# A change to a kernel

A Trainium2 kernel in Tile. Each change is traced through the code before it is run; then its result is given, and at the end why.

## The inputs

From the reference program:

~~~python
D_MODEL = 2048
BATCH = 1
SEQ = 1024
DEPTH = 1
HEAD_DIM = 128
N_Q_HEADS = 8
N_KV_HEADS = 2
GQA_GROUP = N_Q_HEADS // N_KV_HEADS
ATTN_WIDTH = N_Q_HEADS * HEAD_DIM
KV_WIDTH = N_KV_HEADS * HEAD_DIM
WINDOW = 128
BLOCK = 128
SPAN = BLOCK + 2 * WINDOW
N_BUCKETS = 32
MAX_DISTANCE = 128
POOL_SIZES = (2, 4, 8, 16)
N_POOL_GROUPS = len(POOL_SIZES)
POOL_WIDTH = D_MODEL // 2
POOL_GROUP_WIDTH = POOL_WIDTH // N_POOL_GROUPS
SPLIT_WIDTHS = (ATTN_WIDTH, KV_WIDTH, KV_WIDTH, ATTN_WIDTH, POOL_WIDTH, POOL_WIDTH)
SPLIT_POINTS = tuple(int(s) for s in np.cumsum(SPLIT_WIDTHS)[:-1])
IN_WIDTH = int(sum(SPLIT_WIDTHS))
N_BRANCHES = 2
EPS = 1e-6
NEG_INF = -1e30
kernel_name = "hybrid_swa_pool_gated_encoder"
_drawn_inputs = setup_inputs
def setup_inputs(seed: int = 0) -> dict:
    key = jax.random.key(seed)
    ks = jax.random.split(key, 18)
    D = D_MODEL
    nrm = lambda k, shape, s: jax.random.normal(k, shape, jnp.float32) * s
    return {
        "x": nrm(ks[0], (BATCH, SEQ, D), 1.0),
        "c": nrm(ks[1], (BATCH, D), 1.0),
        "rel_bias_table": nrm(ks[2], (N_BUCKETS, N_Q_HEADS), 0.5),
        "w_ada": nrm(ks[3], (DEPTH, D, 3 * D), 0.1 * D ** -0.5),
        "b_ada": nrm(ks[4], (DEPTH, 3 * D), 0.02),
        "pre_norm_g": 1.0 + nrm(ks[5], (DEPTH, D), 0.05),
        "post_norm_g": 1.0 + nrm(ks[6], (DEPTH, D), 0.05),
        "w_in": nrm(ks[7], (DEPTH, D, IN_WIDTH), D ** -0.5),
        "attn_sink": nrm(ks[8], (DEPTH, N_Q_HEADS), 0.5),
        "w_pool_group": nrm(ks[9], (DEPTH, N_POOL_GROUPS, POOL_GROUP_WIDTH, POOL_GROUP_WIDTH),
                            POOL_GROUP_WIDTH ** -0.5),
        "pool_scale": 1.0 + nrm(ks[10], (DEPTH, POOL_WIDTH), 0.1),
        "w_branch_attn": nrm(ks[11], (DEPTH, ATTN_WIDTH, D), ATTN_WIDTH ** -0.5),
        "w_branch_pool": nrm(ks[12], (DEPTH, POOL_WIDTH, D), POOL_WIDTH ** -0.5),
        "w_merge": nrm(ks[13], (DEPTH, D, N_BRANCHES * D), D ** -0.5),
        "b_merge": nrm(ks[14], (DEPTH, N_BRANCHES * D), 0.02),
        "w_out": nrm(ks[15], (DEPTH, D, D), D ** -0.5),
    }
def setup_inputs(seed=0):
    import zlib
    import numpy as np
    out = dict(_drawn_inputs(seed))
    spreads = {}
    factors = {'rel_bias_table': 8.0,
     'b_ada': 2.788,
     'pre_norm_g': 8.0,
     'post_norm_g': 8.0,
     'attn_sink': 8.0,
     'pool_scale': 8.0,
     'w_branch_attn': 5.722,
     'b_merge': 37.48}
    for name, (base, spread) in spreads.items():
        noise = np.random.default_rng([zlib.crc32(name.encode()), seed]).standard_normal(out[name].shape)
        drawn = base * np.exp(spread * noise) if base else spread * noise
        out[name] = __import__('jax').numpy.asarray(drawn.astype(out[name].dtype))
    for name, factor in factors.items():
        out[name] = (out[name] * factor).astype(out[name].dtype)
    return out
~~~

## The kernel

This version passes the check below. Parts that the changes do not touch are left out, as marked.

~~~python
import math
from collections import deque
from functools import partial
from contextlib import ExitStack, contextmanager
import numpy as np
import concourse.bass as bass
import concourse.tile as tile
from concourse import mybir
from concourse.masks import make_identity
from concourse._compat import with_exitstack
F32 = mybir.dt.float32
F32R = mybir.dt.float32r
AF = mybir.ActivationFunctionType
ALU = mybir.AluOpType
AX = mybir.AxisListType
PSUM = bass.MemoryType.PSUM
DRAM = bass.MemoryType.DRAM
P = 128
S = 1024
D = 2048
KT = D // P
NH = 8
# ... lines 23 to 25 left out
LINE = 512
# ... lines 27 to 32 left out
SEEDED = ("z0", "z1")
MOVING = ("B11", "T3", "T2", "B21", "T4", "T1", "B22")
@with_exitstack
def encoder_layer(ctx: ExitStack, tc: tile.TileContext, x, c, table, w_ada, b_ada, pre_g,
# ... lines 37 to 43 left out
    def pool(name, bufs=1, **kw):
        return tc.tile_pool(name=name, bufs=bufs, reuse_waits="tile", **kw)
    const = ctx.enter_context(pool("const"))
    big = ctx.enter_context(pool("big", 56))
    wp = ctx.enter_context(pool("wpool"))
    dram = ctx.enter_context(tc.tile_pool(name="dram", bufs=1, space=DRAM))
    psum = ctx.enter_context(tc.tile_pool(name="psum", bufs=4, space=PSUM))
    cnt, pairs_ = [0], [0]
    def uid(s):
        cnt[0] += 1
        return f"{s}_{cnt[0]}"
# ... lines 55 to 57 left out
        return big.tile(list(shape), dt, tag="big", name=uid(name))
    def f32(ap):
        return ap.bitcast(F32)
    def keep(ins):
        return tc.keep_in_program_order(ins)
    def split(hi, lo, src, pin=False):
# ... lines 64 to 68 left out
    def add(o, a, b, eng=None):
# ... lines 70 to 73 left out
    store = nc.sync.dma_start
    ident = const.tile([P, P], F32, name="ident")
# ... lines 76 to 79 left out
    cols = const.tile([P, 104], F32, name="cols")
# ... lines 81 to 88 left out
    line_d = dram.tile([NH, LINE], F32, name="line_d")
# ... lines 90 to 110 left out
    def fill_op(op, js, h1, h2, t2, now=3):
        def b11(j):
            put(op, "B11", j, h1[j][0])
            sub(h1[j][0], t2[j], h1[j][0])
        def b21(j):
            put(op, "B21", j, h2[j][0])
            sub(h2[j][0], h2[j][0], t2[j])
        groups = [b11] + [lambda j, n=n, s=s: put(op, n, j, s(j)) for n, s in
                          (("T3", lambda j: h1[j][0]), ("T2", lambda j: t2[j]))] + [b21] + \
            [lambda j, n=n, s=s: put(op, n, j, s(j)) for n, s in
             (("T4", lambda j: h2[j][0]), ("T1", lambda j: h1[j][1]), ("B22", lambda j: h2[j][1]))]
        def fill():
            for j in js:
                groups[0](j)
            groups.pop(0)
        for _ in range(now):
            fill()
        fills.extend([fill] * len(groups))
    def load_raws(w, n0, rows, js, pin=False):
# ... lines 130 to 139 left out
    def rows_apart(w, js, kh):
        r0 = (kh * len(js) + js[0]) * P
        return w[r0:r0 + len(js) * P].rearrange("(k p) n -> p k n", p=P)
    def rows_in_turn(part):
        def rows(w, js, kh):
            r0 = (part * 8 + 2 * js[0]) * P
            return w[r0:r0 + 2 * len(js) * P].rearrange("(k h p) n -> h p k n", h=2, p=P)[kh]
        return rows
    def load_parts(ev, part):
        parts = {}
        for blk in ("22", "21", "11", "12"):
            parts[blk] = ev.tile([P, 512], F32, tag="ev", name=uid("part"))
            load(parts[blk], part(blk))
        return parts
    def strassen(w, n0, rows, js, op, ev, finish, part=None, raws=None, given=(), bias=None, factor=None, ahead=False):
        nj = len(js)
        raws = raws or load_raws(w, n0, rows, js)
        a11, a21, a12, a22 = (raws[kh][:, :, nt * P:(nt + 1) * P] for kh in range(2) for nt in range(2))
        parts = load_parts(ev, part) if callable(part) else part
# ... lines 159 to 169 left out
        def new(name):
            return ev.tile([P, 512], F32, tag="ev", name=uid(name))
        def read(name, blk, ps):
            t = new(name)
            if bias and name == "u2":
                nc.scalar.activation(t, ps, AF.Identity, bias=bias[blk])
                add(t, t, parts[blk])
                return t
            if part is None or name == "u2":
                nc.scalar.activation(t, ps, AF.Copy)
# ... lines 180 to 182 left out
            elif part is not None:
                add(t, ps, parts[blk])
            return t
        def add_all(t, ps, blk):
            nc.vector.scalar_tensor_tensor(t, ps, bias[blk], parts[blk], op0=ALU.add, op1=ALU.add)
# ... lines 188 to 195 left out
        def first_weights():
# ... lines 197 to 203 left out
            add(a21, a21, a22)
            sub(a11, a21, a11)
            yield prep(a11)
        def times(blk):
            if bias:
                nc.vector.tensor_tensor(parts[blk], parts[blk], factor[:, int(blk[1]) - 1], ALU.mult)
        wts = first_weights()
        pairs_[0] += 1
        bx, bz, bv = bank("mm", "X"), bank(SEEDED[pairs_[0] % 2], "Z"), bank("mm", "V")
# ... lines 213 to 215 left out
        nc.scalar.activation(bz, bx, AF.Copy)
# ... lines 217 to 235 left out
        nc.scalar.activation(u4, bz, AF.Copy)
        add(p7, p7, u4)
# ... lines 238 to 243 left out
    def block(d, n0):
        def at(blk):
            r0 = n0 + (P if blk[0] == "2" else 0)
            s0 = 512 if blk[1] == "2" else 0
            return d[r0:r0 + P, s0:s0 + 512]
        return at
    def to_dram(dst, gate=False):
        def finish(blk, ps, addend, res):
            if ps is not None and addend is None:
                nc.scalar.activation(res, ps, AF.Copy)
            elif ps is not None:
                add(res, ps, addend)
            if gate:
                nc.scalar.activation(res, res, AF.Silu)
            store(dst(blk), res)
        return finish
    late, fills = [], deque()
    def flush():
        if late:
            next(late.pop())
# ... lines 264 to 276 left out
        late.append(gen)
    def weight_of(n0):
        return (w_in, n0) if n0 < NIN else (w_merge, n0 - NIN)
    mid = ExitStack()
    xa = mid.enter_context(pool("xa", 5))
    xa2 = mid.enter_context(pool("xa2"))
    ramp = ExitStack()
    rp = ramp.enter_context(pool("ramp"))
    ev_ctx = ExitStack()
# ... lines 286 to 298 stand in the diff
    ones = xa2.tile([P, P], F32, name="ones")
    nc.gpsimd.memset(ones, 1.0)
    b1 = xa2.tile([P, 4], F32, name="b1")
    shz = xa2.tile([P, 4, 32], F32, name="shz")
# ... lines 303 to 325 stand in the diff
        for q in qs:
            xts[si, q] = slot("xt", F32)
            keep(load(xts[si, q], x[si * P:(si + 1) * P, q * 512:(q + 1) * 512]))
    def fetch_halves(h):
        for si in range(4):
            if h == 0:
                xts[si, 0] = slot("xt", F32)
            keep(load(xts[si, 0][:, h * 256:(h + 1) * 256], x[si * P:(si + 1) * P, h * 256:(h + 1) * 256]))
    def claim_turned(ks):
        for k in ks:
            for s in range(2):
                if k % 4 == 3:
                    xT[k, s] = rp.tile([P, 512], F32, name=f"xT{k}_{s}")
# ... lines 339 to 342 left out
    def square_of(si, q, by_vector, to=None):
        xt = xts[si, q]
        to = xt if to is None else to
        if by_vector:
            keep(nc.vector.scalar_tensor_tensor(to, xt, 1.0, xt, op0=ALU.mult, op1=ALU.mult,
                                                accum_out=ssq_x[:, si, q:q + 1]))
        else:
            keep(nc.scalar.activation(to, xt, AF.Square, accum_out=ssq_x[:, si, q:q + 1]))
# ... lines 351 to 357 left out
    held = {(i, nt): xa.tile([P, 2, 512], F32, tag="xa", name=uid("held")) for i in range(2) for nt in "12"}
    def factors():
        t = ep.tile([P, 2, NB], F32, name="rms")
        keep(nc.vector.tensor_reduce(t[:, 0], ssq_x, op=ALU.add, axis=AX.X))
        keep(nc.scalar.activation(t[:, 1], t[:, 0], AF.Sqrt, bias=eps_t, scale=1.0 / D))
        keep(nc.vector.reciprocal(rstd, t[:, 1]))
    diags = []
    def factor_diagonals():
        for s in range(2):
            diags.append(ev.tile([P, 512], F32, tag="ev", name=uid("diag")))
            for m in range(4):
                at, factor = diags[s][:, m * P:(m + 1) * P], rstd[:, 4 * s + m:4 * s + m + 1]
                if m % 2:
                    keep(nc.scalar.activation(at, ident, AF.Copy, scale=factor))
                else:
                    keep(nc.vector.tensor_scalar(at, ident, factor, None, op0=ALU.mult))
    def spread_factors():
        for s, tag in enumerate(SEEDED):
            ps = bank(tag, "RB")
            keep(nc.tensor.matmul(ps, ones, diags[s], start=True, stop=True))
            keep(nc.scalar.activation(rb[:, s], ps, AF.Copy))
    def scale_row(si):
        keep(nc.scalar.activation(xts[si, 1], xts[si, 1], AF.Copy, scale=rstd[:, si:si + 1]))
    def turn_part(s, ks, tags):
        for k, tag in zip(ks, tags):
            tbanks[s, k] = bank(tag, "XT")
        for m in range(4):
            for k in ks:
                keep(nc.tensor.transpose(tbanks[s, k][:, m * P:(m + 1) * P],
                                         xts[4 * s + m, k // 4][:, k % 4 * P:(k % 4 + 1) * P], ident))
    def take_turned(s, k, by_vector):
        if by_vector:
            keep(nc.vector.tensor_copy(xT[k, s], tbanks[s, k]))
        else:
            keep(nc.scalar.activation(xT[k, s], tbanks[s, k], AF.Copy))
    def ada_tile(j, q):
        at = xa.tile([P, 2, 4, P], F32, tag="xa", name=uid("ada"))
        for kk in range(2):
            r0 = (2 * q + kk) * P
            keep(load(at[:, kk].rearrange("p (g h) n -> p g (h n)", g=2),
                      w_ada[r0:r0 + P, 0:2 * D].rearrange("p (g n) -> p g n", g=2)[:, :, j * 256:(j + 1) * 256]))
        return at
# ... lines 400 to 410 stand in the diff
            if q == 0:
                st_["pv"] = bank("at", "GEMV")
            pv = st_["pv"][:, 0:n * P]
            for kc in range(4 * q, 4 * q + 4):
                g = kc % 4 * 32
                keep(nc.tensor.matmul(pv[g:g + 32, :], vec[:, kc, :], tile_of(kc), start=kc < 4,
                                      stop=kc >= kcs - 4, tile_position=(0, g)))
            if 4 * q + 4 == kcs:
                st_["acc"] = xa2.tile([P, 4, P], F32, tag="acc", name=uid("acc"), bufs=2)
                keep(nc.scalar.activation(st_["acc"][:, 0:n], pv.rearrange("p (g n) -> p g n", g=n), AF.Copy))
        return [partial(step, q) for q in range(kcs // 4)] + [lambda: then(sum_columns(st_["acc"], n))]
    def scale_columns(j, pm):
        for kh in range(2):
            k = 2 * j + kh
            keep(nc.vector.tensor_scalar(modc[:, 1, kh, j:j + 1], pm[:, kh:kh + 1], b1[:, k:k + 1],
                                         cols[:, 48 + k:49 + k], op0=ALU.add, op1=ALU.mult))
    def shift_columns(pm):
        keep(nc.vector.tensor_tensor(modc[:, 0, :, 0:2], pm.rearrange("p (j h) -> p h j", h=2),
                                     cols[:, 16:20].rearrange("p (j h) -> p h j", h=2), ALU.add))
        keep(nc.vector.tensor_copy(shz[:, :, 0].rearrange("p (j h) -> p h j", h=2), modc[:, 0, :, 0:2]))
    def fetch_scales(j):
        tiles = []
        for m in range(KT // 2):
            tiles.append(slot("ada", F32, (P, 2, 256)))
            keep(load(tiles[m], w_ada[2 * m * P:(2 * m + 2) * P, D + j * 256:D + (j + 1) * 256]
# ... lines 436 to 443 left out
    def mod_columns(j, pm):
        tc.keep_in_program_order(nc.vector.tensor_tensor(
            modc[:, :, :, j], pm.rearrange("p (g h) -> p g h", g=2),
            cols[:, 16:48].rearrange("p (g k) -> p g k", g=2)[:, :, 2 * j:2 * j + 2], ALU.add))
        keep(nc.vector.scalar_tensor_tensor(modc[:, 1, :, j], modc[:, 1, :, j], 1.0,
                                            cols[:, 48 + 2 * j:50 + 2 * j], op0=ALU.add, op1=ALU.mult))
    def ada_slots(j, kcs=range(KT)):
        tiles = []
        for kc in kcs:
            tiles.append(slot("ada", F32, (P, 4, P)))
            load(tiles[-1].rearrange("p (g h) n -> p g (h n)", g=2),
                 w_ada[kc * P:(kc + 1) * P, 0:2 * D].rearrange("p (g n) -> p g n", g=2)
                 [:, :, j * 256:(j + 1) * 256])
        return tiles
    def modulation(j, tile_of, pin=False, apart=False):
        st_ = {}
        def step(q, between=None):
# ... lines 461 to 463 left out
            for kc in range(4 * q, 4 * q + 4):
                g = kc % 4 * 32
                ins = nc.tensor.matmul(pv[g:g + 32, :], scz[:, kc, :], tile_of(kc), start=kc < 4,
                                       stop=kc >= 12, tile_position=(0, g))
                if pin:
                    tc.keep_in_program_order(ins)
            if q == 3:
                acc = xa2.tile([P, 4, P], F32, tag="acc", name=uid("acc"), bufs=2)
                tc.keep_in_program_order(
                    nc.scalar.activation(acc, pv.rearrange("p (g n) -> p g n", g=4), AF.Copy))
                if between:
                    between()
                st_["acc"] = acc
                if not apart:
                    columns()
        def columns():
            mod_columns(j, sum_columns(st_["acc"]))
        return [partial(step, q) for q in range(4)] + [columns]
    def weigh(acc, t, kc):
        if kc == 0:
            ins = nc.vector.tensor_scalar(acc, t, sc[:, 0:1], None, op0=ALU.mult)
        else:
            ins = nc.vector.scalar_tensor_tensor(acc, t, sc[:, kc:kc + 1], acc,
                                                 op0=ALU.mult, op1=ALU.add)
        tc.keep_in_program_order(ins)
    def ada_sums(j):
        st_ = {}
        def load_(q):
            st_[q] = xa.tile([P, 2, 4, P], F32, tag="xa", name=uid("ada"))
            for kk in range(2):
                r0 = (2 * q + kk) * P
                keep(load(st_[q][:, kk].rearrange("p (g h) n -> p g (h n)", g=2),
                          w_ada[r0:r0 + P, 0:2 * D].rearrange("p (g n) -> p g n", g=2)
                          [:, :, j * 256:(j + 1) * 256]))
        def sum_(q):
            if q == 0:
                if j == 6:
                    accs["both"] = gp.tile([P, 1024], F32, tag="acc", name=uid("acc"), bufs=2)
                accs[j] = (xa2.tile([P, 512], F32, tag="acc", name=uid("acc"), bufs=2) if j < 6 else
                           accs["both"][:, (j - 6) * 512:(j - 5) * 512])
            at = st_.pop(q)
# ... lines 505 to 507 left out
    def modulate(eng, t, k, to=None):
        j, kh = k // 2, k % 2
        if eng is nc.scalar:
            return eng.activation(t if to is None else to, t, AF.Identity, scale=modc[:, 1, kh, j:j + 1], bias=modc[:, 0, kh, j:j + 1])
        return eng.tensor_scalar(t, t, modc[:, 1, kh, j:j + 1], modc[:, 0, kh, j:j + 1],
                                 op0=ALU.mult, op1=ALU.add)
    op = new_op()
    PAIRS = (NIN + 2 * D) // 256
# ... lines 516 to 537 left out
        for name, src in (("T3", b11), ("T4", b21), ("T1", b12), ("B22", b22)):
            put(op, name, j, src)
    right = {}
    def raw_operands(j, s, turned=False):
        for kh, name in enumerate(("B11", "B21") if s == 0 else ("B12", "B22")):
# ... lines 543 to 545 left out
            keep(nc.scalar.activation(hi, src, AF.Copy, scale=a))
            keep(nc.vector.scalar_tensor_tensor(lo, src, a, f32(hi), op0=ALU.mult, op1=ALU.subtract))
    def block_of(j, kh, s):
        return xT[2 * j + kh, s]
    def scale_turned(kh, s):
        for j in range(2):
            keep(nc.vector.scalar_tensor_tensor(block_of(j, kh, s), block_of(j, kh, s), modc[:, 1, kh, j:j + 1],
                                                rb[:, s], op0=ALU.mult, op1=ALU.mult))
# ... lines 554 to 556 left out
    def sums_unshifted():
# ... lines 558 to 561 left out
        for j in range(2):
            keep(nc.scalar.activation(op["T1"][j][0], block_of(j, 0, 1), AF.Copy))
# ... lines 564 to 570 left out
    def sums_over():
        for j in range(2):
            keep(sub(block_of(j, 0, 1), block_of(j, 1, 0), t2[j]))
            keep(nc.scalar.activation(op["T4"][j][0], block_of(j, 0, 1), AF.Copy))
# ... lines 575 to 578 left out
    def put_shifted(name, src_of, shift_of):
        for j in range(2):
            keep(nc.scalar.activation(op[name][j][0], src_of(j), AF.Identity, bias=shift_of(j)))
        for j in range(2):
            hi, lo = op[name][j]
            keep(nc.vector.scalar_tensor_tensor(lo, src_of(j), shift_of(j), f32(hi), op0=ALU.add, op1=ALU.subtract))
# ... lines 585 to 590 left out
    A = range(AHEAD_PAIRS)
    bias_of = {}
    def ramp_gen(js, i, parts, last, **kw):
        w, n0 = weight_of(RAMP_ORDER[i])
        dst = block(part_d, RAMP_ORDER[i]) if last else block(ramp_d[i], 0)
        return strassen(w, n0, rows_in_turn(0), js, op, ev, to_dram(dst), parts, raws.pop(0), ahead=True, **kw)
# ... lines 597 to 605 left out
    pc = bank(SEEDED[1], "pc")
    keep(nc.tensor.transpose(pc[:, 0:16], crow, ident[0:16, 0:16]))
# ... lines 608 to 637 left out
    def wide_weights(i, j, by_vector=False):
        hi, lo = (wp.tile([P, 2, 256], F32R, tag=t, name=uid(t), bufs=4) for t in ("whi", "wlo"))
        src = wide[i // 2, j][:, :, i % 2 * 256:i % 2 * 256 + 256]
        weights0[i, j] = hi, lo
        if by_vector:
            keep(nc.vector.tensor_copy(hi, src))
        else:
            keep(nc.scalar.activation(hi, src, AF.Copy))
        return partial(low_weights, lo, src, hi)
# ... lines 647 to 649 left out
    def plain_block(i, blk, j, tag=None, part=range(6)):
        nt, s = int(blk[0]) - 1, int(blk[1]) - 1
        whi, wlo = weights0[i, j]
        mov = (op["B11"][j], op["B21"][j]) if s == 0 else (right[j], op["B22"][j])
        if tag:
            opened[i, blk] = bank(tag, "PB")
        for n in part:
            kh, w, m = ((0, whi, 0), (1, whi, 0), (0, wlo, 0), (1, wlo, 0), (0, whi, 1), (1, whi, 1))[n]
            keep(nc.tensor.matmul(opened[i, blk], w[:, kh, nt * P:(nt + 1) * P], mov[kh][m], start=j == n == 0,
                                  stop=j == 1 and n == 5, skip_group_check=True))
    def hold(i, blk):
        keep(nc.scalar.activation(held[i, blk[0]][:, int(blk[1]) - 1], opened.pop((i, blk)), AF.Copy))
    def store_held():
        for (i, nt), t in held.items():
            r0 = (int(nt) - 1) * P
            keep(store(ramp_d[i][r0:r0 + P, :], t.rearrange("p a n -> p (a n)")))
    def put_by(i, blk):
        t = ev.tile([P, 512], F32, tag="ev", name=uid("c"))
        keep(nc.scalar.activation(t, opened.pop((i, blk)), AF.Copy))
        nc.gpsimd.dma_start(block(ramp_d[i], 0)(blk), t)
    def warm(n):
        b = bank("at", "WARM")
        for _ in range(n):
            keep(nc.tensor.matmul(b[:, 0:P], ident, ident, start=True, stop=True))
# ... lines 674 to 686 left out
    def turn_next(tags, by_vector=False):
        s, ks = rounds.popleft()
        turn_part(s, ks, tags)
        return [partial(take_turned, s, k, by_vector) for k in ks]
    def whole_block(i, blk):
        plain_block(i, blk, 0, "sc" if blk[1] == "1" else "mm")
        plain_block(i, blk, 1)
    g = row_sums(scz, scales[0], partial(scale_columns, 0), 2)
    g[0]()
    g[1]()
# ... lines 697 to 713 stand in the diff
    raw_operands(0, 1, True)
    for k in range(2):
        take_turned(1, k, k == 1)
    PAIR = (("12", "mm"), ("22", "mm"))
    for blk, tag in PAIR:
        plain_block(0, blk, 0, tag, range(2))
    for blk, _ in PAIR:
        plain_block(0, blk, 0, None, range(2, 6))
    turn_part(1, (2, 3), ("at", "at"))
    turn_part(0, (2, 3), SEEDED)
    for n in (1, 0):
        for k in (2, 3):
            take_turned(n, k, k == 3)
    wide_weights(1, 0)()
    for si in range(2):
        square_of(si, 0, si % 2 == 1)
# ... lines 730 to 735 stand in the diff
    raw_operands(1, 1)
# ... lines 737 to 743 stand in the diff
    plain_block(0, "11", 1)
    hold(0, "11")
    plain_block(0, "21", 1)
    hold(0, "21")
    norm_row(1)
    plain_block(0, "12", 1)
    hold(0, "12")
    wide_weights(2, 0)()
    norm_row(2)
    plain_block(0, "22", 1)
    hold(0, "22")
    plain_block(1, "11", 1)
    hold(1, "11")
    norm_row(3)
    plain_block(1, "21", 1)
    hold(1, "21")
    wide_weights(2, 1)()
# ... lines 761 to 779 left out
    low = [wide_weights(3, j) for j in range(2)]
# ... lines 781 to 783 left out
    for step in low:
# ... lines 785 to 809 left out
    keep(add(*(raws[0][kh][:, :, nt * P:(nt + 1) * P] for kh, nt in ((0, 1), (0, 1), (1, 1)))))
    keep(sub(*(raws[0][0][:, :, nt * P:(nt + 1) * P] for nt in (0, 1, 0))))
    dif = xa2.tile([P, 2], F32, name="dif")
# ... lines 813 to 831 left out
    late_sums = {5: group2[:1], 7: group2[1:4], 8: group2[4:], 17: group3[:4], 19: group3[4:],
                 11: (fetch_lines,), 24: (bias_rows,),
                 26: (lambda: keep(nc.vector.tensor_scalar(nsink_t, sink_t, -1.0, None, op0=ALU.mult)),)}
    side = deque((lambda n=n: [step() for step in late_sums.get(n, ())]) for n in range(27))
    parts = {}
    def get_parts(i, ev):
        parts[i] = load_parts(ev, block(ramp_d[i], 0))
# ... lines 839 to 842 left out
    def fetch_again(half):
# ... lines 844 to 849 left out
        def then(pm):
            t = xa2.tile([P, 4], F32, name=uid("bias"))
            keep(nc.vector.tensor_copy(t, pm))
# ... lines 853 to 856 left out
    for n, i in enumerate(range(AHEAD_PAIRS, RAMP)):
# ... lines 858 to 861 left out
        if i == RAMP - 1:
            at.append((4, partial(get_parts, SECOND[0], ev)))
# ... lines 864 to 893 left out
    ev = ev_ctx.enter_context(pool("ev1a", 6, side="right"))
# ... lines 895 to 942 left out
                gacc[q] = gp.tile([P, 1024], F32, tag="acc", name=uid("gacc"), bufs=2)
# ... lines 944 to 955 left out
        for k, src in enumerate((b_ada[0, 2 * D:3 * D], post_g[0])):
# ... lines 957 to 960 left out
        for n, src in enumerate(srcs):
# ... lines 962 to 969 left out
    def late_rows():
        pm = sum_rows("PMR", [accs[j] for j in range(4, 8)])
        gsum["m"] = xa.tile([P, 1024], F32, tag="xa", name="msum")[:, 0:512]
        nc.scalar.activation(gsum["m"], pm, AF.Copy)
    def late_columns():
        pt = bank("at", "PMT")
# ... lines 976 to 1017 left out
    ev = ev_ctx.enter_context(pool("ev1b", 6, side="right"))
# ... lines 1019 to 1028 left out
    def turn_x(si, q, xt):
        pt = bank("sc")
# ... lines 1031 to 1035 left out
    held = {}
# ... lines 1037 to 1056 left out
    ev = ev_ctx.enter_context(pool("ev2", 7, side="right"))
# ... lines 1058 to 1070 left out
    with pool("attn") as ap:
# ... lines 1072 to 1092 left out
        qraw, q, bt, g, pr, pv, opened = {}, {}, {}, {}, {}, {}, []
        LAG_T, LAG_V = 1, 2
        UNITS = [(hp, j) for hp in range(NH // 2) for j in range(NB)]
# ... lines 1096 to 1119 left out
        def scores(u, e):
# ... lines 1121 to 1132 left out
            nc.vector.tensor_tensor_reduce(out=p, in0=sps, in1=bt[e][:, off:off + n * P],
                                           scale=-1.0, scalar=nsink_t[:, h:h + 1], op0=ALU.add,
# ... lines 1135 to 1141 left out
        def turn(u, e):
            _, n = blk(UNITS[u][1])
# ... lines 1144 to 1146 left out
            pt = bank(("at", "sc")[e], "PT")
# ... lines 1148 to 1164 left out
        def gated(u, po):
            hp, j = UNITS[u]
            qs = slice(j % 4 * P, (j % 4 + 1) * P)
            for e in range(2):
                nc.vector.tensor_tensor(g[e][:, qs], po[:, e * P:(e + 1) * P], g[e][:, qs], ALU.mult)
                if j % 4 == 3:
                    h = 2 * hp + e
                    store(ya_d[h * P:(h + 1) * P, (j - 3) * P:(j + 1) * P], g[e])
        def step(u, e):
# ... lines 1174 to 1187 left out
            if e == 1:
                if opened:
                    gated(*opened.pop())
# ... lines 1191 to 1205 left out
    with pool("pool") as pp:
        pooled, sil = {}, {}
        def window(g, w, j):
# ... lines 1209 to 1215 left out
            while n < w:
                nxt = pp.tile([P, S + 2 * PAD], F32, tag="win", name=f"win{i}_{n}", bufs=2)
                d0, d1 = (1, 0) if n == 1 else (n // 2, n // 2)
                lo_, hi_ = lo_ + d0, hi_ - d1
                add(nxt[:, lo_:hi_], cur[:, lo_ - d0:hi_ - d0], cur[:, lo_ + d1:hi_ + d1])
                cur, n = nxt, 2 * n
            win = cur[:, PAD:PAD + S]
            for e in list(range(w // 2)) + list(range(S - w // 2 + 1, S)):
                n_e = min(S, e + w // 2) - max(0, e - w // 2)
                nc.vector.tensor_scalar(win[:, e:e + 1], win[:, e:e + 1], float(w) / n_e, None,
                                        op0=ALU.mult)
            nc.vector.scalar_tensor_tensor(win, win, 1.0 / w, u[:, PAD:PAD + S],
                                           op0=ALU.mult, op1=ALU.subtract)
# ... lines 1229 to 1233 left out
        def mix(g, j):
# ... lines 1235 to 1243 left out
            if i < NH - 1:
# ... lines 1245 to 1248 left out
            for s in range(2):
# ... lines 1250 to 1256 left out
                nc.vector.scalar_tensor_tensor(sg[:, sl], ps, cols[:, 96 + i:97 + i], sg[:, sl],
                                               op0=ALU.mult, op1=ALU.mult)
            store(yp_d[i * P:(i + 1) * P, :], sg)
# ... lines 1260 to 1273 left out
    def y_steps(yd, store_to, load=load):
        def get(k, s):
            t = sp.tile([P, 512], F32, tag="y", name=uid("y"), bufs=16)
            load(t, yd[k * P:(k + 1) * P, s * 512:(s + 1) * 512])
            h1, h2, _ = store_to
# ... lines 1279 to 1284 left out
    ys = [({}, {}, {}), ({}, {}, {})]
    side.extend(y_steps(ya_d, ys[0], nc.gpsimd.dma_start))
# ... lines 1287 to 1293 left out
    ev = ev_ctx.enter_context(pool("ev3", 6, side="right"))
    ssq = const.tile([P, NB, 4], F32, name="ssq_o")
    def put_op(n, jp, op, m, t2):
        name = MOVING[n]
        b11, b12, b21, b22 = (m[kh][jp][:, :, c * 256:(c + 1) * 256] for kh in range(2) for c in range(2))
        src = {"B11": b11, "T3": b11, "T2": t2[jp], "B21": b21, "T4": b21, "T1": b12, "B22": b22}[name]
        hi, lo = slot("mh", F32R, (P, 2, 256)), slot("ml", F32R, (P, 2, 256))
        split(hi, lo, src, True)
        op[name][jp] = hi, lo
        if name == "B11":
            keep(sub(b11, t2[jp], b11))
        elif name == "B21":
            keep(sub(b21, b21, t2[jp]))
# ... lines 1307 to 1313 stand in the diff
            ysrc.close()
            ev_ctx.close()
            ev_ctx = ExitStack()
            ev = ctx.enter_context(pool("ev4", 4, side="right"))
            mr = ctx.enter_context(pool("mraw", side="right"))
            def merged_tiles():
                return [[mr.tile([P, 2, 512], F32, tag="m", name=uid("m"), bufs=2 * JP) for _ in range(JP)]
                        for _ in range(2)]
            def merged_sums(m, t2, jp):
# ... lines 1323 to 1331 left out
        def fetch_gate(i, blk, b=b):
            gt = ev.tile([P, 512], F32, tag="gt", name=uid("gt"), bufs=4)
            load(gt, block(proj_d, NIN + b * D + i * 256)(blk))
            gates[i, blk] = gt
            shut.append((gt, 64 + b * KT + 2 * i + (1 if blk[0] == "2" else 0)))
        def open_gate():
            gt, col = shut.popleft()
            keep(nc.scalar.activation(gt, gt, AF.Sigmoid, bias=cols[:, col:col + 1]))
        sums_to = {}
        def fetch_sum(i, blk, b=b):
            if blk[1] == "1":
                dst = mt[int(blk[0]) - 1][i // 2][:, i % 2]
            else:
                dst = ev.tile([P, 512], F32, tag="pv", name=uid("pv"), bufs=2)
# ... lines 1346 to 1351 left out
        for _ in range(4):
            fetch_gate(*wanted.popleft())
        for i in range(8):
            def finish(blk, ps, addend, res, gates=gates, shut=shut, open_gate=open_gate, i=i, b=b):
                gt = gates.pop((i, blk))
                if ps is not None and addend is None:
                    keep(nc.vector.tensor_tensor(res, ps, gt, ALU.mult))
                else:
                    if ps is not None:
                        add(res, ps, addend)
                    keep(nc.vector.tensor_tensor(res, res, gt, ALU.mult))
                if b == 0:
                    store(block(mp_d, i * 256)(blk), res)
                else:
                    dst = sums_to.pop((i, blk))
                    add(dst, dst, res)
                    if blk[1] == "2":
                        store(block(m_d, i * 256)(blk), dst)
# ... lines 1370 to 1379 left out
            run(strassen(w, i * 256, rows_apart, range(4), op, ev, finish), side,
# ... lines 1381 to 1387 left out
    def weights(name, i, jp):
# ... lines 1389 to 1391 left out
        else:
            n0 = (name[1] == "2") * (D // 2) + i * 512
            load(raw, wo_rows(int(name[2]) - 1)[:, 2 * jp:2 * jp + 2, n0:n0 + 512])
        return raw
    def out_mm(pb, op, name, j, t, w, first, last):
        ts_ = slice(t * P, (t + 1) * P)
        hi, lo = (o_[:, j % 2, ts_] for o_ in op[name][j // 2])
        nc.tensor.matmul(pb, hi, w[0], start=first, stop=False, skip_group_check=True)
        nc.tensor.matmul(pb, lo, w[0], start=False, stop=False, skip_group_check=True)
        nc.tensor.matmul(pb, hi, w[1], start=False, stop=last, skip_group_check=True)
    xrow, held = {}, {}
    def rows_of(T, n):
        return out[T * P:(T + 1) * P, n * 512:(n + 1) * 512]
    def square(src, T, n):
        nc.scalar.activation(bank("at", "junk"), src, AF.Square, accum_out=ssq[:, T, n:n + 1])
    def row_scale(T):
        s_ = const.tile([P, 3], F32, tag="st", name=uid("st"), bufs=4)
        nc.vector.tensor_reduce(s_[:, 0:1], ssq[:, T], op=ALU.add, axis=AX.X)
        nc.scalar.activation(s_[:, 1:2], s_[:, 0:1], AF.Sqrt, bias=eps_t, scale=1.0 / D)
        nc.vector.reciprocal(s_[:, 2:3], s_[:, 1:2])
        return s_[:, 2:3]
    def rest_of_row(T):
        s_ = const.tile([P, 3], F32, tag="st", name=uid("st"), bufs=4)
        nc.vector.tensor_reduce(s_[:, 1:2], ssq[:, T, 2:4], op=ALU.add, axis=AX.X)
        add(s_[:, 1:2], s_[:, 1:2], ssq[:, T, 0:1])
        nc.vector.tensor_scalar(s_[:, 0:1], s_[:, 1:2], 1.0 / D, EPS, op0=ALU.mult, op1=ALU.add)
        return s_
    def scale_of(T, s_):
        nc.scalar.activation(s_[:, 1:2], ssq[:, T, 1:2], AF.Sqrt, bias=s_[:, 0:1], scale=1.0 / D)
        nc.vector.reciprocal(s_[:, 2:3], s_[:, 1:2])
        return s_[:, 2:3]
    def finish_block(T, n, scale, store=store):
# ... lines 1424 to 1429 stand in the diff
    def row_tiles():
        m = mr.tile([P, 2, 512], F32, tag="m", name=uid("mo"), bufs=2 * JP)
        return m[:, 0], m[:, 1]
    first_raws = []
    last_raws, last_weights = [], []
    def fetch_last_weight(j):
        last_raws.append(slot("wr", F32))
        keep(load(last_raws[j], ws_rows("S4")[:, j, 512:1024]))
    def split_last_weight(j):
        last_weights.append((slot("whi"), slot("wlo")))
        split(*last_weights[j], last_raws[j], True)
    def out_pair(half, i, op, between, after=None):
# ... lines 1442 to 1445 left out
        def fetch_gain():
            for nh in range(2):
                g[nh] = ev.tile([P, 512], F32, tag="ev", name=uid("pg"))
                n0 = nh * (D // 2) + i * 512
                load(g[nh], pg_d[0:1, n0:n0 + 512].to_broadcast([P, 512]))
        def split_weights(wname):
            for jp in range(JP):
                raw = first_raws.pop(0) if wname == "A11" and first_raws else weights(wname, i, jp)
# ... lines 1454 to 1475 left out
        def tiles(name):
            tag, bufs = {"p7": ("gt", 4), "u2": ("gt", 4), "c11": ("ev", 4), "u4": ("pv", 2)}[name]
            return [ev.tile([P, 512], F32, tag=tag, name=uid(name), bufs=bufs) for _ in range(2)]
        def copies(ts, pbs):
            for t in range(2):
                nc.scalar.activation(ts[t], pbs[t], AF.Copy)
            return ts
        def result(blk, t, src, dst):
            T, nh = half * 4 + (int(blk[1]) - 1) * 2 + t, int(blk[0]) - 1
            n = 2 * nh + i
            square(src, T, n)
            nc.vector.tensor_tensor(dst, src, g[nh], ALU.mult)
            if stays:
                held[T, n] = dst
            else:
                nc.gpsimd.dma_start(o_d[T * P:(T + 1) * P, n * 512:(n + 1) * 512], dst)
        def kept(tag):
            return list(row_tiles()) if half == 1 and i == 0 else tiles(tag)
        bx, bz, bv = ([bank(tag, b) for tag in tags] for b, tags in
                      (("X", ("mm", "mm")), ("Z", SEEDED), ("V", ("sc", "sc"))))
        product("A11", "B11", bx, True)
        fetch_gain()
        for t in range(2):
            nc.scalar.activation(bz[t], bx[t], AF.Copy)
# ... lines 1500 to 1508 left out
        for t in range(2):
            add(u2[t], bv[t], u2[t])
            result("21", t, u2[t], u2[t])
        product("S1", "T1", bz)
        u4 = copies([slot("u4", F32) for _ in range(2)] if final else tiles("u4"), bz)
        for t in range(2):
            add(p7[t], p7[t], u4[t])
# ... lines 1516 to 1518 left out
            c12 = kept("u4")
            for t in range(2):
                result("12", t, bz[t], c12[t])
            return
        after()
        c12 = [slot("c12", F32) for _ in range(2)]
        rest = [rest_of_row(6 + t) for t in range(2)]
        for t in range(2):
            for j, w in enumerate(last_weights):
# ... lines 1528 to 1534 stand in the diff
    side = deque()
    ring = deque()
    def first_rows(T, n):
        def place(name):
            ring.rotate(-1)
            return ring[-1]
        def fetch():
            if (T, n) not in held:
                held[T, n] = place("fo")
                keep(load(held[T, n], o_d[T * P:(T + 1) * P, n * 512:(n + 1) * 512]))
            keep(fetch_x_block(T, n, place))
        def put_out():
            if T not in scales:
                scales[T] = row_scale(T)
            finish_block(T, n, scales[T], nc.gpsimd.dma_start)
        return fetch, put_out
    def steps(n):
        for _ in range(n):
# ... lines 1553 to 1572 left out
    def between_10(n, jp):
        if n == 0:
            put_op(6, jp, ops[1], nextm, nextt2)
            if jp == JP - 1:
                for _ in range(4):
                    ring.extend(row_tiles())
                todo = [first_rows(T, b) for b, Ts in ((1, (2, 3, 0, 1)), (3, range(4)), (0, range(4)), (2, range(4)))
                        for T in Ts]
# ... lines 1581 to 1599 left out
    def third_block():
        assert not side
        for T in (4, 5):
            scale = row_scale(T)
            for b in range(4):
                finish_block(T, b, scale)
# ... lines 1606 to 1609 left out
_INS = ['x', 'c', 'rel_bias_table', 'w_ada', 'b_ada', 'pre_norm_g', 'post_norm_g', 'w_in',
        'attn_sink', 'w_pool_group', 'pool_scale', 'w_branch_attn', 'w_branch_pool', 'w_merge',
        'b_merge', 'w_out']
def _bucket_rows():
# ... lines 1614 to 1619 left out
    rows = np.zeros((33, LINE), np.float32)
    ok = n <= 128
    rows[bucket[ok], np.arange(LINE)[ok]] = 1.0
    rows[32, ~ok] = NEG
    return rows
def kernel(**inputs):
# ... lines 1626 to 1630 left out
    for name, a in given:
        arrays[f"in_{name}_dram"] = a
        args.append(nc.dram_tensor(f"in_{name}_dram", a.shape, mybir.dt.from_np(a.dtype),
                                   kind="ExternalInput").ap())
    args.append(nc.dram_tensor("out_0_dram", (1, S, D), F32, kind="ExternalOutput").ap())
# ... lines 1636 to 1639 left out
~~~

## The check

Each version is built for the chip and then run in the instruction-level simulator with its race detector on. The run must end, and the outputs must be finite and agree with the reference within bounds. A version can fail by a data race, a semaphore race, a deadlock, NaN or inf, wrong values, a read of memory that it has not written, or a refusal by the build. The simulator fills memory that was never written with NaN and refuses most reads of bytes that still belong to an earlier tile. Tile gives a tile its slot at its first write; tiles of one tag take their slots in the order in which the code first writes them, while other ready work may be reordered; a deadlock over slots is found when the kernel is built.

## Change 1, to the kernel above

~~~diff
--- before.py
+++ after.py
@@ -286,13 +286,16 @@
     ev = ev_ctx.enter_context(pool("ev1", 9, side="right"))
     early = ExitStack()
     ep = early.enter_context(pool("early", side="right"))
-    rows = ev.tile([P, 512], F32, tag="ev", name="rows")[0:104, 0:P]
+    rows = ev.tile([P, 512], F32, tag="ev", name="rows")[0:48, 0:P]
     crow = ev.tile([P, 512], F32, tag="ev", name="crow")[0:16, 0:P]
     keep(nc.scalar.dma_start(crow, c[0].rearrange("(r p) -> r p", p=P)))
-    for r0, src in ((0, c[0]), (16, b_ada[0, 0:D]), (32, b_ada[0, D:2 * D]),
-                    (48, pre_g[0]), (64, b_merge[0]), (96, pool_scale[0])):
-        n = src.shape[0] // P
-        keep(nc.gpsimd.dma_start(rows[r0:r0 + n, :], src.rearrange("(r p) -> r p", p=P)))
+    def fetch_rows(to, *srcs):
+        r0 = 0
+        for src in srcs:
+            n = src.shape[0] // P
+            keep(nc.gpsimd.dma_start(to[r0:r0 + n, :], src.rearrange("(r p) -> r p", p=P)))
+            r0 += n
+    fetch_rows(rows, b_ada[0, 0:2 * D], pre_g[0])
     nsink_t = const.tile([P, NH], F32, name="nsink_t")
     scz = xa2.tile([P, KT, 32], F32, name="scz")
     nc.vector.memset(scz, 0.0)
@@ -303,23 +306,30 @@
     nc.gpsimd.memset(shz, 0.0)
     def small_vectors():
         pr = bank("at", "pr")
-        keep(nc.tensor.transpose(pr[:, 0:104], rows, ident[0:104, 0:104]))
-        keep(nc.vector.tensor_copy(cols, pr[:, 0:104]))
+        keep(nc.tensor.transpose(pr[:, 0:48], rows, ident[0:48, 0:48]))
+        keep(nc.vector.tensor_copy(cols[:, 16:64], pr[:, 0:48]))
         keep(nc.vector.tensor_scalar(b1, cols[:, 32:36], 1.0, None, op0=ALU.add))
-    tab = const.tile([33, NH], F32, name="tab")
+    tab = xa2.tile([33, 32], F32, name="tab")
     nc.gpsimd.memset(tab, 1.0)
     lines = {}
     def fetch_lines():
-        lines["oh"] = ev.tile([P, 512], F32, tag="ev", name="oh")[0:33, :]
-        keep(nc.gpsimd.dma_start(tab[0:32, :], table))
+        t = ev.tile([P, 512], F32, tag="ev", name="oh")
+        lines["oh"], lines["rows"] = t[0:33, :], t[64:104, 0:P]
+        keep(nc.gpsimd.dma_start(tab[0:32, 0:NH], table))
         keep(nc.gpsimd.dma_start(lines["oh"], onehot))
         keep(nc.gpsimd.dma_start(sink_t, sink[0:1, :].to_broadcast([P, NH])))
+        fetch_rows(lines["rows"], b_merge[0], pool_scale[0])
     def bias_rows():
         pb = bank("at", "BIAS")
-        keep(nc.tensor.matmul(pb[0:NH, :], tab, lines["oh"], start=True, stop=True))
-        bl = ev.tile([P, 512], F32, tag="ev", name="bl")[0:NH, :]
-        keep(nc.scalar.activation(bl, pb[0:NH, :], AF.Copy))
-        nc.gpsimd.dma_start(line_d, bl)
+        for g in range(4):
+            keep(nc.tensor.matmul(pb[32 * g:32 * g + 32, 0:P], tab, lines["oh"][:, g * P:(g + 1) * P],
+                                  start=True, stop=True, tile_position=(0, 32 * g)))
+        keep(nc.tensor.transpose(pb[:, P:P + 40], lines["rows"], ident[64:104, 64:104]))
+        bl = ev.tile([P, 512], F32, tag="ev", name="bl")[:, 0:P]
+        keep(nc.scalar.activation(bl, pb[:, 0:P], AF.Copy))
+        keep(nc.vector.tensor_copy(cols[:, 64:104], pb[:, P:P + 40]))
+        for g in range(4):
+            nc.gpsimd.dma_start(line_d[:, g * P:(g + 1) * P], bl[32 * g:32 * g + NH])
     PART = [range(8), range(8, 16)]
     xT, xts, tbanks = {}, {}, {}
     def fetch_row(si, qs):
@@ -400,11 +410,8 @@
     def sum_columns(acc, n=4):
         pt = bank("at", "PM")
         for g in range(n):
-            keep(nc.tensor.transpose(pt[:, g * P:(g + 1) * P], acc[:, g, :], ident))
-        pm = xa2.tile([P, 4], F32, tag="pm", name=uid("pm"), bufs=2)
-        keep(nc.vector.tensor_reduce(pm[:, 0:n], pt.rearrange("p (g k r) -> p g k r", g=4, k=4)[:, 0:n, :, 0],
-                                     op=ALU.add, axis=AX.X))
-        return pm
+            keep(nc.tensor.matmul(pt[:, g:g + 1], acc[:, g, :], ones[:, 0:1], start=True, stop=True))
+        return pt[:, 0:n]
     def row_sums(vec, tile_of, then, n=4, kcs=KT):
         st_ = {}
         def step(q):
@@ -697,17 +704,20 @@
     g[2]()
     small_vectors()
     g[3]()
+    turn_part(0, (0,), SEEDED[:1])
+    low = wide_weights(0, 0, True)
     g[4]()
-    wide_weights(0, 0, True)()
-    turn_part(0, (0, 1), SEEDED)
+    turn_part(0, (1,), SEEDED[1:])
+    low()
     raw_operands(0, 0, True)
     for k in range(2):
         take_turned(0, k, k == 1)
     PAIR = (("11", "sc"), ("21", "sc"))
     for blk, tag in PAIR:
-        plain_block(0, blk, 0, tag, range(2))
-    for blk, _ in PAIR:
-        plain_block(0, blk, 0, None, range(2, 4))
+        plain_block(0, blk, 0, tag, (0,))
+    for n in (2, 1, 3):
+        for blk, _ in PAIR:
+            plain_block(0, blk, 0, None, (n,))
     turn_part(1, (0, 1), ("at", "at"))
     for blk, _ in PAIR:
         plain_block(0, blk, 0, None, range(4, 6))
@@ -730,6 +740,7 @@
     g = row_sums(scz, scales[1], partial(scale_columns, 1), 2)
     for step in g[:4]:
         step()
+    plain_block(1, "11", 0, SEEDED[0], range(2))
     g[4]()
     wide_weights(0, 1)()
     raw_operands(1, 0)
@@ -737,7 +748,7 @@
     for si in range(2, 8):
         square_of(si, 0, si % 2 == 1)
     keep(nc.scalar.activation(ep.tile([P, 1], F32, name="root"), eps_t, AF.Sqrt))
-    plain_block(1, "11", 0, SEEDED[0])
+    plain_block(1, "11", 0, None, range(2, 6))
     plain_block(1, "21", 0, SEEDED[1])
     wide_weights(1, 1)()
     norm_row(0)
@@ -1307,7 +1318,7 @@
     ops = [new_op(JP), new_op(JP)]
     for b, w in enumerate((w_ba, w_bp)):
         op = new_op()
-        fill_op(op, range(4), *ys[b], now=7 if b else 3)
+        fill_op(op, range(4), *ys[b], now=3)
         if b == 0:
             side.extend(y_steps(yp_d, ys[1]))
         else:
@@ -1424,6 +1435,11 @@
         r = held.pop((T, n))
         keep(nc.vector.scalar_tensor_tensor(r, r, scale, xrow.pop((T, n)), op0=ALU.mult, op1=ALU.add))
         store(rows_of(T, n), r)
+    def finish_apart(T, n, scale):
+        r = held.pop((T, n))
+        keep(nc.scalar.activation(r, r, AF.Copy, scale=scale))
+        nc.gpsimd.tensor_tensor(r, r, xrow.pop((T, n)), ALU.add)
+        nc.scalar.dma_start(rows_of(T, n), r)
     def fetch_x_block(T, n, tile_of):
         xrow[T, n] = tile_of("xr")
         return load(xrow[T, n], x[T * P:(T + 1) * P, n * 512:(n + 1) * 512])
@@ -1528,7 +1544,9 @@
                 out_mm(bz[t], op, "B22", j, t, w, False, j == len(last_weights) - 1)
             result("12", t, bz[t], c12[t])
             scale = scale_of(6 + t, rest[t])
-            for n in (0, 2, 3, 1):
+            if t == 1:
+                finish_apart(6 + t, 3, scale)
+            for n in (0, 2, 1) if t == 1 else (0, 2, 3, 1):
                 finish_block(6 + t, n, scale)
     nextm, nextt2 = [], {}
     scales = {}
~~~

### Trace

1. Hunks, in order.
- `rows` shrinks to 48 rows; `fetch_rows` loads b_ada[0:2D] and pre_g.
- `small_vectors` fills cols 16:64; `tab` becomes [33,32] in `xa2`.
- `fetch_lines` places b_merge and pool_scale at partitions 64..103 of the "oh" tile.
- `bias_rows` uses four column tiles and one transpose in one "at" bank, then copies to cols 64:104 and four stores.
- `sum_columns` becomes matmuls against `ones`, returning PSUM.
- The start is reordered: transposes, `low`, and the parts of `plain_block`.
- `plain_block(1,"11",0)` is split around `g[4]()`.
- `fill_op` of the branch loop goes from `now=7 if b else 3` to `now=3`.
- `finish_apart` is added and used for t == 1, n == 3.

2. Rows. b_ada[0, 0:2D] has 4096 elements, so n = 32 and r0 runs 0 to 32; pre_g gives 16, ending at 48. The copy to `cols[:, 16:64]` puts shift at 16..31, scale at 32..47 and gain at 48..63. `b1` reads cols[:, 32:36] and `scale_columns` reads `48 + k`, so both are covered. cols 0:16 is no longer written. The printed lines take c from `crow` through `pc`, and no printed line reads cols 0:16; lines 608 to 637 are left out.

3. Late columns. b_merge has 32 rows, at partitions 64..95, and pool_scale has 8, at 96..103. After the transpose they are cols 64..95 and 96..103. The readers are `open_gate` (64 + b*KT + ...) and `mix` (96 + i), both written after side step 24 runs `bias_rows`. `fetch_lines` at step 11 precedes it, so the writer comes first.

4. `bias_rows` values. `tab` is 1.0 everywhere, then rows 0..31, columns 0..7 take the table; row 32 stays 1.0 as the NEG row requires. Group g writes 32 partitions from 32g, columns 0..127, with M = 32, so all of `pb[:, 0:P]` is written before the copy. `bl[32g:32g+8]` goes to `line_d[:, g*P:(g+1)*P]`, whose shape is [8,128]. These agree.

5. Does the transpose share a bank with a different row tile? The bias matmuls use rows 0..32 and the transpose rows 64..103, both into `pb`. The Trainium skill's PSUM page says different row tiles must not write one bank together, and measures the error for row tiles of one tiling mode. Here the column extents are 32 and 128. Whether K = 33 takes 64 or 128 rows is not printed. This stays a possible bank conflict, not a certain one. The ACT and DVE reads of the bank are on different engines and are serialised by Tile.

6. `sum_columns`. `acc[:, g, :]` is [128 K, 128 M] and `ones[:, 0:1]` is [128, 1], so the product sums over all partitions. The old code took only r = 0 of each group of 32. `scz` and `shz` are zeroed and `shz` is written at column 0 only; a vector of that form makes rows r != 0 zero, so the sums match. `ones` is set by memset early. Consumers take one PSUM input each: `scale_columns`, `mod_columns` and `shift_columns` pair pm with SBUF. The old function returned all four columns and the new one returns n. With n = 2 only pm[:, 0:2] is read; the four-column readers need n = 4, which is the default. The bank is now held only until those Vector reads, and these read `b1` and `cols`, filled by `small_vectors` before `g[4]`.

7. The start. `turn_part(0,(0,),SEEDED[:1])` takes z0 and the second call z1, both before `raw_operands(0, 0, True)`. `low()` writes wlo before n = 2 reads it. The n order is 0; 2, 1, 3; then 4, 5: each appears once, and `start=j == n == 0` comes first for each block. Blocks 11 and 21 open at n = 0 with tag "sc". Nothing is lost.

8. Early `plain_block(1,"11",0,SEEDED[0],range(2))`. It needs z0, last held by `tbanks[0,2]`, whose `take_turned` precedes it. weights0[1,0] is set by `wide_weights(1, 0)()` and B11, B21 of j = 0 are already made. The second call passes tag None with n 2..5, so the sum continues in the same bank.

9. `finish_apart`. Pool adds two SBUF tiles, which is legal; the store from ACT reads `r` after the Pool add through Tile's dependency. For t == 1, blocks 3 and then 0, 2, 1 are all finished once. Its values equal r*scale + x.

10. `fill_op` with now=3. `groups` has seven members: B11, T3, T2, B21, T4, T1, B22. With `now=7` in trip b = 1, all seven ran inside the call. Now three run, and four copies of `fill` go to `fills`. These read `h2[j][0]`, `t2[j]`, `h1[j][1]`, `h2[j][1]` later. What becomes of those sources? `get` makes the `h1` and `h2` tiles among them with `sp.tile([P, 512], ..., tag="y", bufs=16)` and puts them in `store_to`, that is `ys[1]`. In trip b = 1 the next lines are `ysrc.close()`, `ev_ctx.close()`, then pools `ev4` and `mr`. The opening of `sp` is left out; the name `ysrc` and the former drain of seven point to its being closed there.

11. Follow it on. In trip b = 0 no close follows, so deferral is harmless. In trip b = 1, B21, T4, T1 and B22, four j each, are read and partly rewritten (`sub(h2[j][0], h2[j][0], t2[j])`) after the close. New tiles then follow: `gt` by `fetch_gate`, `m` by `merged_tiles`, "ev" by the first `strassen`. A release depends on every accessor of its tile, so tiles placed over y bytes would wait for the late fills. Those fills are issued inside the `strassen` whose earlier products need `ev4` tiles and whose kept gate work needs `gt`. The wait then points backwards against the code order, a cycle over slots. How the builder treats access to a closed pool's tile is not stated.

12. Weighing. Steps 2 to 4 and 6 to 9 close. Step 5 is possible only. Step 10 arises in every build, since the four deferred fills always come after the close. The forecast is a failure there, most likely a deadlock over slots found at the build, with a bad read of released bytes next.

Verdict before the run: it deadlocks (chance of passing: 13 in 100).

### Result

The version passed the check.

## Why change 1 passed

A near version was refused by the build:

~~~text
ValueError: I-20282: Engine Pool is invalid for TensorScalarPtr instruction. Must be DVE. A scalar_tensor_tensor runs only on the Vector engine (DVE), and the compiler refuses the program. Use nc.vector.scalar_tensor_tensor
  line 1650, in kernel: encoder_layer(tc, *args)
  line 1622, in encoder_layer: out_pair(1, 1, ops[1], between_11, third_block)
  line 1543, in out_pair: finish_block(6 + t, 3, scale, nc.scalar.dma_start, nc.gpsimd)
  line 1436, in finish_block: keep(eng.scalar_tensor_tensor(r, r, scale, xrow.pop((T, n)), op0=ALU.mult, op1=ALU.add))
~~~

From that version to this one:

~~~diff
--- before.py
+++ after.py
@@ -1432,8 +1432,13 @@
         nc.vector.reciprocal(s_[:, 2:3], s_[:, 1:2])
         return s_[:, 2:3]
-    def finish_block(T, n, scale, store=store, eng=nc.vector):
+    def finish_block(T, n, scale, store=store):
         r = held.pop((T, n))
-        keep(eng.scalar_tensor_tensor(r, r, scale, xrow.pop((T, n)), op0=ALU.mult, op1=ALU.add))
+        keep(nc.vector.scalar_tensor_tensor(r, r, scale, xrow.pop((T, n)), op0=ALU.mult, op1=ALU.add))
         store(rows_of(T, n), r)
+    def finish_apart(T, n, scale):
+        r = held.pop((T, n))
+        keep(nc.scalar.activation(r, r, AF.Copy, scale=scale))
+        nc.gpsimd.tensor_tensor(r, r, xrow.pop((T, n)), ALU.add)
+        nc.scalar.dma_start(rows_of(T, n), r)
     def fetch_x_block(T, n, tile_of):
         xrow[T, n] = tile_of("xr")
@@ -1541,5 +1546,5 @@
             scale = scale_of(6 + t, rest[t])
             if t == 1:
-                finish_block(6 + t, 3, scale, nc.scalar.dma_start, nc.gpsimd)
+                finish_apart(6 + t, 3, scale)
             for n in (0, 2, 1) if t == 1 else (0, 2, 3, 1):
                 finish_block(6 + t, n, scale)
~~~

The place closest to breaking is the tail, where one block of the last row is moved off the Vector engine. The near version passed `nc.gpsimd` into `finish_block`, so `eng.scalar_tensor_tensor` was issued on Pool. The build refused it with I-20282: that instruction "runs only on the Vector engine (DVE)". This rule comes from the message.

Now `finish_block` names `nc.vector.scalar_tensor_tensor`, and `finish_apart` splits the formula. `nc.scalar.activation(r, r, AF.Copy, scale=scale)` multiplies by the per-partition scale, and `nc.gpsimd.tensor_tensor(r, r, xrow.pop((T, n)), ALU.add)` adds x. The Trainium skill's GPSIMD page describes a Pool TENSOR_TENSOR add of this kind. Pool may not touch PSUM; `xrow` is filled by a DMA, so it is not there, and the accepted build indicates the same for `r`. Scale, add and store share `r`, so Tile orders ACT, Pool and the ACT-queue store. For t = 1, block 3 goes here and `(0, 2, 1)` skips it, so no block is popped twice.

The `bias_rows` bank still takes matmuls from row 0 and a transpose from row 64. The PSUM page warns about different row tiles in one bank, measured within one tiling mode. The passing version has this pattern; its effect on a chip is not run.

The trace in hindsight. Steps 11 and 12 went wrong. Step 10 counted the four deferred fills rightly, but it inferred from the name `ysrc` and the former drain of seven that the call frees the y tiles under them, although it admitted that the opening of `sp` is not printed; the pass does not settle that point. Step 11 then wrote "The wait then points backwards against the code order, a cycle over slots" without naming one fill operand, or one pinned instruction ahead of a fill, that waits for an `ev4` tile. The printed `fill_op` reads `h1`, `h2` and `t2`, rewrites `h1[j][0]` and `h2[j][0]`, and fills `op` entries through `put`, whose body is left out; no `gt`, `m` or "ev" tile appears in it. Step 11 had itself stated that a release depends on every accessor, which gives a wait and not a cycle. Step 12 was right that the deferred fills come after the close "in every build", but it took that order for a failure, which steps 10 and 11 did not support.

Step 9 reached the right answer on `finish_apart` but, on the choice of engine, said only that the operands are in SBUF. It did not say why `tensor_tensor` is allowed on Pool while the fused form is not. Step 5 was right to stay open.

To carry over. When a fused Vector operation is moved to Pool, check that Pool takes that very instruction, and if not, that the split into a scale and a `tensor_tensor` add keeps the formula and its order.
